# A change to a kernel

A Trainium2 kernel in raw Bass. Each change is traced through the code before it is run; then its result is given, and at the end why.

## The inputs

From the reference program:

~~~python
D_MODEL = 1024
BATCH = 1
SEQ = 512
DEPTH = 1
MEM_LEN = 256
HG_HEADS = 4
HG_DK = 128
HG_DV = 128
HG_WIDTH = HG_HEADS * HG_DV
HG_CHUNK = 64
SG_GROUPS = 4
SG_DIM = 128
SG_WIDTH = SG_GROUPS * SG_DIM
SG_CHUNK = 128
MIX_WIDTH = HG_WIDTH + SG_WIDTH
IN_WIDTH = 4 * HG_WIDTH + 2 * SG_WIDTH
X_HEADS = 4
X_HEAD_DIM = D_MODEL // X_HEADS
D_FF = 2816
ALPHA = (2.0 * DEPTH) ** 0.25
BETA = (8.0 * DEPTH) ** -0.25
LN_EPS = 1e-5
HEAD_DIM = 64
N_Q_HEADS = 8
N_KV_HEADS = 2
Q_PER_KV = N_Q_HEADS // N_KV_HEADS
ATTN_WIDTH = N_Q_HEADS * HEAD_DIM
KV_WIDTH = N_KV_HEADS * HEAD_DIM
ROPE_PAIRS = HEAD_DIM // 4
ROPE_THETA = 10000.0
Q_BLOCK = 128
POOL_WINDOWS = (2, 4, 8, 16)
N_POOL_GROUPS = len(POOL_WINDOWS)
POOL_WIDTH = D_MODEL - ATTN_WIDTH
POOL_GROUP_DIM = POOL_WIDTH // N_POOL_GROUPS
MIX_WIDTH_2 = ATTN_WIDTH + POOL_WIDTH
IN_WIDTH_2 = ATTN_WIDTH + 2 * KV_WIDTH + POOL_WIDTH
D_FF_2 = ((8 * D_MODEL // 3 + 255) // 256) * 256
GRID_W = 64
EPS = 1e-6
def setup_inputs(seed=0):
    out = dict(first_inputs(seed))
    for name, value in second_inputs(seed + 1).items():
        if name != "x":
            out[name + "_2"] = value
    return out
def setup_inputs(seed=0):
    import zlib
    import numpy as np
    out = dict(_drawn_inputs(seed))
    spreads = {}
    factors = {'ln1_b': 4.378,
     'hg_norm_g': 4.742,
     'sg_ln_g': 6.535,
     'sg_ln_b': 8.0,
     'sg_b_s': 4.916,
     'ln2_b': 5.184,
     'mem_ln_g': 8.0,
     'mem_ln_b': 8.0,
     'ln3_b': 5.337,
     'ln4_b': 5.355,
     'q_norm_g_2': 8.0,
     'k_norm_g_2': 8.0,
     'pool_b_2': 5.959,
     'pool_scale_2': 2.829,
     'norm2_g_2': 3.077}
    for name, (base, spread) in spreads.items():
        noise = np.random.default_rng([zlib.crc32(name.encode()), seed]).standard_normal(out[name].shape)
        drawn = base * np.exp(spread * noise) if base else spread * noise
        out[name] = __import__('jax').numpy.asarray(drawn.astype(out[name].dtype))
    for name, factor in factors.items():
        out[name] = (out[name] * factor).astype(out[name].dtype)
    return out
~~~

## The kernel

This version passes the check below. Parts that the changes do not touch are left out, as marked.

~~~python
from contextlib import ExitStack
import numpy as np
import concourse.bass as bass
from concourse import mybir
F32 = mybir.dt.float32
F32R = mybir.dt.float32r
I32 = mybir.dt.int32
ACT = mybir.ActivationFunctionType
ALU = mybir.AluOpType
AX = mybir.AxisListType
P = 128
T = 512
D = 1024
KD = D // P
TT = T // P
# ... lines 16 to 20 left out
XH = 4
QH = 8
HD = 64
# ... lines 24 to 33 left out
COLS = (slice(0, HALF), slice(HALF, T))
# ... lines 35 to 40 left out
def shape_constants():
# ... lines 42 to 46 left out
    mats[C_HEAD] = (i[:, None] // HD == i[None, :] // HD) / HD
    q = HD // 4
# ... lines 49 to 53 left out
    for g in range(2):
        for d in range(P):
            mats[C_DUP0 + g, g * HD + d % HD, d] = 1.0
# ... lines 57 to 68 left out
    for d in range(P):
        ang[d] = (row if (d % HD) < HD // 2 else col) * freq[d % q]
# ... lines 71 to 78 left out
def build(nc, A, out):
    ctx = ExitStack()
    with ctx:
        def sem(name):
            return ctx.enter_context(nc.semaphore(name))
# ... lines 84 to 91 left out
        bank = [ctx.enter_context(nc.psum_tensor(f"bank{i}", [P, T], F32)) for i in range(8)]
        res = sb("res", [P, KD, T])
        ahi = sb("ahi", [P, KD, T], F32R)
        squares = sb("squares", [P, KD, T], at=top[0])
        alo = sb("alo", [P, KD, T], F32R)
# ... lines 97 to 103 left out
        small = sb("small", [P, 64])
# ... lines 105 to 112 left out
        def region(start):
            at = [arena + start]
            def take(name, shape, dt=F32):
                t = sb(name, shape, dt, at=at[0])
                at[0] += int(np.prod(shape[1:])) * 4
                return t
            return take
        KB = 1024
        take = region(0)
# ... lines 122 to 129 left out
        WORK = 16 * KB
        take = region(WORK)
        hid = take("hid", [P, max(PARTS), 2, T], F32R)
        hhi, hlo = hid[:, :, 0, :], hid[:, :, 1, :]
        take = region(WORK)
        xin = take("xin", [P, TT, D])
        take = region(WORK + 92 * KB)
        vrow = take("vrow", [P, P])
        wsin = take("wsin", [P, SG, P])
        take = region(WORK)
# ... lines 140 to 156 left out
        take = region(0)
# ... lines 158 to 164 left out
        take = region(WORK)
        memin = take("memin", [P, MT, D])
        mhi = take("mhi", [P, KD, MEM], F32R)
        mlo = take("mlo", [P, KD, MEM], F32R)
        mval = take("mval", [P, MVAL, MEM])
        kx = take("kx", [P, KD, MEM])
        vx = take("vx", [P, MT, D])
        vxt = take("vxt", [P, 2, MEM])
        take = region(WORK + 48 * KB)
        qx = take("qx", [P, KD, T])
        take = region(WORK)
        px = take("px", [P, 2, TT, MEM])
        pxT = take("pxT", [P, 2, MT, T])
        take = region(WORK)
        sst = take("sst", [P, QH, T], F32R)
        skv = take("skv", [P, 2, T])
# ... lines 181 to 187 stand in the diff
        rope = take("rope", [P, 2, T])
# ... lines 189 to 194 stand in the diff
        r3 = take("r3", [P, T])
        pa = take("pa", [P, T + 16])
        pb = take("pb", [P, T + 16])
        take = region(WORK + 32 * KB)
        ob = take("ob", [P, 2, TT, P])
        assert ARENA >= WORK + 94 * KB + 512, ARENA
        ident = mats[:, C_ID, :]
        def vcol(row):
            return vecs[:, row:row + 1]
        S_LB, S_OML, S_E0, S_E1, S_EPS5, S_EPS6, S_NM, S_SM, S_RI = 0, 4, 8, 12, 16, 17, 20, 28, 36
        class Phase:
            def __init__(self, name, kind, base, K, n, src):
                self.name, self.kind, self.base, self.K, self.n, self.src = name, kind, base, K, n, src
        phases, blocks = {}, []
        def add(name, kind, K, n, src):
# ... lines 210 to 233 left out
        add("out2", "lin", KD, KD, lambda j: cols(A["w_out_2"][0], 0, KD, j))
# ... lines 235 to 248 left out
        act_dve = sem("operand_tile_by_dve")
# ... lines 250 to 294 left out
            def link(ins):
                n[0] += 1
                ins.then_inc(s, 1)
                eng.wait_ge(s, n[0])
            return link
        POOL, DVE = 0, 1
        DVE_SPLITS = ("out", "mk", "mv", "xq", "xo", "in2", "out2")
# ... lines 302 to 306 left out
        for b in range(len(blocks)):
            own = (lo_pool, lo_dve)[lo_owner(b)]
            LO[b] = own, 1 + sum(x[0] is own for x in LO.values())
# ... lines 310 to 325 left out
        def split_hi(eng, b):
# ... lines 327 to 329 left out
            eng.copy(whi[:, b % 4, 0:n], wraw[:, b % RAW, 0:n]).then_inc(hi_ready, 1)
# ... lines 331 to 369 left out
        def multiply_two(eng, ph, xhi, xlo, width, ready, before=None, order=None):
# ... lines 371 to 420 left out
        MAKERS = {"f1": [DVE] * KD, "out": [DVE, POOL] * (KD // 2), "xq": [DVE] * KD, "xo": [DVE] * KD, "out2": [DVE] * KD}
# ... lines 422 to 425 left out
        HALF_MAKERS = [DVE, POOL] * (KD // 2)
# ... lines 427 to 434 left out
        def low_half(norm, h, k):
            own = HALF_MAKERS[k]
            return (HALVED[norm].lo_pool, HALVED[norm].lo_dve)[own].at(
                h * HALF_MAKERS.count(own) + HALF_MAKERS[:k + 1].count(own))
# ... lines 439 to 445 left out
        def operand(layer, k):
            n = [0, 0]
            for name, makers in MAKERS.items():
                for i, m in enumerate(makers):
                    n[m] += 1
                    if name == layer and i == k:
                        return (act_pool, act_dve)[m], n[m]
# ... lines 453 to 507 left out
        s_mul = sem("spatial_gated")
        s_mv = sem("mem_var")
        s_mr = sem("mem_rstd")
        s_mn = sem("mem_normed")
        s_mT = sem("mem_transposed")
        s_ma = sem("mem_affine")
        s_mh = sem("mem_hi")
        s_ml = sem("mem_lo")
        s_vxT = sem("mem_values_transposed")
        s_kv = sem("mem_kv_copied")
        s_sc = sem("scores")
        s_nm = sem("score_maxima")
        s_pe = sem("probabilities")
        s_pn = sem("probabilities_normed")
        s_pT = sem("probabilities_transposed")
        s_pcd = sem("probabilities_copied_dve")
# ... lines 524 to 529 stand in the diff
        s_hrs = sem("head_rstd")
        s_hn = sem("head_normed")
        s_hrot = sem("head_rotated")
        s_hr = sem("head_roped")
        s_sth = sem("queries_hi_stacked")
        s_stl = sem("queries_lo_stacked")
        s_kh = sem("keys_hi")
        s_dup = sem("keys_doubled")
        s_dupc = sem("keys_copied")
        s_svT = sem("self_values_transposed")
        s_pool = sem("pooled")
        s_rcn = [sem(f"counts_loaded{i}") for i in range(2)]
        s_pmm = sem("pool_products")
        s_py = sem("pool_out")
        s_pyh = sem("pool_out_hi")
        STEPS = [(h, n) for h in range(HG) for n in range(len(LEVELS) + 1)]
# ... lines 546 to 576 left out
        for g, (at, b) in enumerate(((11, 6), (15, 6), (19, 6), (21, 4))):
# ... lines 578 to 582 left out
            plan[at + 2] += [("bias", g)]
# ... lines 584 to 586 left out
        plan[23] = ([t for t in plan[23] if t[0] != "bias"] + [("silu", h) for h in range(3)]
# ... lines 588 to 598 left out
                eng.wait_ge(s_prod, k + 1)
            else:
                eng.wait_ge(s_mul, k - HG + 1)
        def halves(t, lv):
            return t.rearrange("p (n two c) -> p n two c", two=2, c=1 << lv)
        def in2_dst(j):
            return skv[:, 0, :] if j == 0 else sq[:, j - 1, :] if j < 5 else skv[:, 1, :] if j == 5 else su[:, j - 6, 8:8 + T]
        plan2 = [[] for _ in range(3)] + [
            [("square", 0), ("square", 1)],
            [("rstd", 0), ("rstd", 1), ("square", 2), ("square", 3)],
            [("rope", 0), ("rope", 1), ("rstd", 2), ("rstd", 3), ("square", 4)],
            [("rope", 2), ("rope", 3), ("stack", 1), ("rstd", 4), ("double", 0)],
            [("rope", 4), ("stack", 2), ("stack", 3), ("take_k", 0), ("turn_v", 0)],
            [("stack", 4), ("take_v", 0), ("scores", 0)],
            [("softmax", 0)]]
        DUP_BANK = (5, 4)
# ... lines 615 to 620 stand in the diff
        block = ctx.enter_context(nc.Block())
        @block.sync
        def _(sp):
            def vec_rows(row, ap, n):
                sp.dma_start(vrow[row:row + n, :], ap).then_inc(s_vec, 16)
            sp.dma_start(mats[:, C_ID, :], A["c_mats"][C_ID]).then_inc(s_ident, 16)
            xv = A["x"][0].rearrange("(n p) d -> p n d", p=P)
            for j in range(2):
                load_block(sp, phases["f1_up0"], j)
            for part in range(4):
                at = slice(part * D // 4, (part + 1) * D // 4)
                sp.dma_start(xin[:, :, at], xv[:, :, at]).then_inc(s_x[part], 16)
            for j in range(2, 4):
                load_block(sp, phases["f1_up0"], j)
            sp.dma_start(mats[:, 1:C_N, :], A["c_mats"][1:C_N].rearrange("n p f -> p n f")).then_inc(s_const, 16)
            for row, name in ((V_LN1G, "ln1_g"), (V_LN1B, "ln1_b"), (V_LN2G, "ln2_g"), (V_LN2B, "ln2_b"),
                              (V_MEMG, "mem_ln_g"), (V_MEMB, "mem_ln_b"), (V_LN3G, "ln3_g"), (V_LN3B, "ln3_b"),
# ... lines 638 to 643 left out
            for row, name in ((V_QN, "q_norm_g_2"), (V_KN, "k_norm_g_2")):
                for half in range(2):
                    sp.dma_start(vrow[row:row + 1, half * HD:(half + 1) * HD], A[name]).then_inc(s_vec, 16)
# ... lines 647 to 669 left out
            sp.wait_ge(*operand("out", KD - 1))
# ... lines 671 to 689 left out
            for j in range(4):
                load_block(sp, phases["out2"], j)
            for n in range(2, 4):
                load_counts(n)
            for j in range(4, KD):
                load_block(sp, phases["out2"], j)
# ... lines 696 to 702 left out
        def _(act):
# ... lines 704 to 717 left out
            def square_tile(ph, norm, j, h=None):
                s, at = HALVED[norm], slice(0, T) if h is None else COLS[h]
# ... lines 720 to 729 left out
            def rstd_half(norm, h):
# ... lines 731 to 737 left out
                link(act.activation(rstd[:, at], src, ACT.Ln, bias=small[:, eps:eps + 1]))
                act.activation(square_half_mean(norm, h), rstd[:, at], ACT.Exp, scale=-0.5).then_inc(s.rstd.sem, 1)
            def affine(norm, h, k):
# ... lines 741 to 743 left out
                if norm != "ln4":
                    act.activation(ahi[:, k, at], res[:, k, at], ACT.Identity, bias=b, scale=g).then_inc(s.hi.sem, 1)
                act.activation(res[:, k, at], res[:, k, at], ACT.Identity, bias=b, scale=g).then_inc(s.normed.sem, 1)
# ... lines 747 to 750 left out
            def cast(norm, h, k):
                s, at = HALVED[norm], COLS[h]
                act.wait_ge(*s.scaled.at(8 * h + k + 1))
                act.copy(ahi[:, k, at], scaled_tile(k)[:, at]).then_inc(s.hi.sem, 1)
# ... lines 755 to 838 left out
            def norm_tail(norm, between=None):
# ... lines 840 to 842 left out
                link(act.activation(rstd[:, :], var[:, 1, :], ACT.Ln, bias=small[:, S_EPS5:S_EPS5 + 1]))
                act.activation(square_mean_of(norm), rstd[:, :], ACT.Exp, scale=-0.5).then_inc(rstd_ready, 1)
                for k in range(KD):
                    act.wait_ge(scaled, k + 1)
                    g, b = vcol(NORMS[norm][1] + k), vcol(NORMS[norm][2] + k)
                    act.activation(ahi[:, k, :], res[:, k, :], ACT.Identity, bias=b, scale=g).then_inc(hi_act, 1)
                    act.activation(res[:, k, :], res[:, k, :], ACT.Identity, bias=b, scale=g).then_inc(normed, 1)
# ... lines 850 to 871 left out
            for k in range(KD):
                act.wait_ge(s_xT, k + 1)
                act.copy(ahi[:, k, :], bank[4 + k % 4][:, :])
                act.copy(res[:, k, :], bank[4 + k % 4][:, :]).then_inc(s_xhi, 1)
                if k == 4:
                    split_hi(act, 2)
            def bound_exps():
                act.wait_ge(s_vecs, 2)
                act.activation(small[:, S_E0:S_E0 + 8], small[:, S_E0:S_E0 + 8], ACT.Exp).then_inc(s_lbe, 1)
            ffn("f1", lambda ph: layer_norm_halves(ph, phases["in"], "ln1"), bound_exps)
            def mixer(kind, n):
                if kind == "forget":
                    wait_in(act, FZ0 + n)
                    link(act.activation(cum[:, n, :], mk[:, n, :], ACT.Sigmoid))
                    act.activation(mk[:, n, :], mk[:, n, :], ACT.Sigmoid, scale=-1.0).then_inc(s_sig, 1)
                elif kind == "logs":
                    use_logs()
                    for h in range(HG):
                        act.wait_ge(s_fg, h + 1)
                        act.activation(cum[:, h, :], cum[:, h, :], ACT.Ln).then_inc(s_lf, 1)
                elif kind == "level" and n in NTH:
                    e = NTH[n]
                    act.wait_ge(s_arg, e + 1)
                    act.activation(dec[:, e % DEC, :], dec[:, e % DEC, :], ACT.Exp).then_inc(s_dexp, 1)
                elif kind == "ends":
# ... lines 897 to 900 left out
                    act.activation(eb[:, :], cum[:, n, :], ACT.Exp).then_inc(s_ebd, 1)
                    act.wait_ge(s_kd, n + 1)
                    act.activation(kend[:, :], kend[:, :], ACT.Exp).then_inc(s_kde, 1)
# ... lines 904 to 906 left out
                elif kind == "normed":
                    act.wait_ge(s_oss, n + 1)
                    link(act.activation(ors[:, :], bank[7][:, :], ACT.Ln, bias=small[:, S_EPS5:S_EPS5 + 1]))
                    act.activation(ors[:, :], ors[:, :], ACT.Exp, scale=-0.5).then_inc(s_ors, 1)
# ... lines 911 to 914 left out
                elif kind == "centre":
                    act.wait_ge(s_sgv, n + 1)
                    link(act.activation(sgr[:, :], sgmv[:, :, 1], ACT.Ln, bias=small[:, S_EPS5:S_EPS5 + 1]))
                    act.activation(sgr[:, :], sgr[:, :], ACT.Exp, scale=-0.5).then_inc(s_sgr, 1)
# ... lines 919 to 929 left out
            for n, k in enumerate(OUT_TILES):
# ... lines 931 to 933 left out
                act.copy(ahi[:, k, :], mixed(k)).then_inc(hi_act, 1)
            use_logs()
            for j in range(KD):
                hi_stream(phases["out"], j)
                square_res(j, phases["out"])
                if j == MEM_AT:
                    act.wait_ge(s_mv, 1)
                    link(act.activation(mrs[:, :], mmv[:, :, 1], ACT.Ln, bias=small[:, S_EPS5:S_EPS5 + 1]))
                    act.activation(mrs[:, :], mrs[:, :], ACT.Exp, scale=-0.5).then_inc(s_mr, 1)
                if j == MEM_AT + 1:
                    for k in range(KD):
                        act.wait_ge(s_ma, k + 1)
                        act.copy(mhi[:, k, :], mval[:, k % MVAL, :]).then_inc(s_mh, 1)
# ... lines 947 to 952 left out
            def cross_exp(h):
                for t in range(TT):
# ... lines 955 to 957 left out
                    i = act.activation(px[:, h % 2, t, :], bank[2 * (h % 2) + t // 2][:, (t % 2) * MEM:(t % 2 + 1) * MEM],
                                       ACT.Exp, bias=small[:, S_NM + 4 * (h % 2) + t:S_NM + 4 * (h % 2) + t + 1],
                                       accum_out=small[:, S_SM + 4 * (h % 2) + t:S_SM + 4 * (h % 2) + t + 1])
                    i.then_inc(s_pe, 1)
            def attended_hi(h):
                for d in range(2):
                    act.wait_ge(s_pv, 2 * h + d + 1)
                    act.copy(ahi[:, 2 * h + d, :], bank[6 + d][:, :]).then_inc(s_ah, 1)
            cross_exp(0)
            for h in range(XH):
                if h >= 2:
                    attended_hi(h - 2)
                if h + 1 < XH:
                    cross_exp(h + 1)
                act.wait_ge(s_pT, 2 * h + 2)
                if h >= 2:
                    act.wait_ge(s_pv, 2 * (h - 1))
                act.copy(pxT[:, h % 2, 1, :], bank[5][:, :]).then_inc(s_pca, 1)
            attended_hi(XH - 2)
            attended_hi(XH - 1)
            layer_norm_halves(phases["xo"], phases["f2_up0"], "ln3")
            ffn("f2", lambda ph: two_norms_halves(ph, phases["in2"]))
            def self_exp(h, t):
                n = TT * h + t
                if h >= QH:
                    return
                act.wait_ge(s_nm, 2 * XH + n + 1)
# ... lines 985 to 992 stand in the diff
                    act.activation(r1[:, j % 2, :], in2_dst(j), ACT.Square).then_inc(s_hsq, 1)
                elif kind == "rstd":
                    act.wait_ge(s_hss, j + 1)
                    link(act.activation(r2[:, j % 2, :], bank[4 + j % 2][:, :], ACT.Ln, bias=small[:, S_EPS6:S_EPS6 + 1]))
                    act.activation(r2[:, j % 2, :], r2[:, j % 2, :], ACT.Exp, scale=-0.5).then_inc(s_hrs, 1)
                elif kind == "stack":
                    act.wait_ge(s_hr, j + 1)
                    for n in range(2):
                        own = slice(HD * n, HD * n + HD)
                        act.copy(sst[own, 2 * (j - 1) + n, :], in2_dst(j)[own, :]).then_inc(s_sth, 1)
                elif kind == "take_k":
                    for g in range(2):
                        act.wait_ge(s_dup, g + 1)
                        act.copy(khi[:, g, :], bank[DUP_BANK[g]][:, :]).then_inc(s_kh, 1)
                elif kind == "softmax":
                    for t in range(TT):
                        self_exp(0, t)
            for j, tasks in enumerate(plan2):
                for task in tasks:
                    prepare(*task)
                if j:
                    hi_stream(phases["in2"], j)
            def take_transposed(h, st):
                act.wait_ge(s_pT, 2 * XH + TT * h + st + 1)
# ... lines 1017 to 1031 stand in the diff
                    act.copy(ahi[:, 4 + POOL_ORDER[n], :], po[:, n % 2, :]).then_inc(s_pyh, 1)
                take_transposed(h, 1)
                self_exp(h + 1, 2)
# ... lines 1035 to 1040 stand in the diff
        @block.gpsimd
        def _(pool):
            link = linker(pool, pool_chain)
            def lo_stream(ph, j):
                pool_weights(pool, ph.base + j + AHEAD)
            def low(norm, h, k):
                s, at = HALVED[norm], COLS[h]
                if HALF_MAKERS[k] == POOL:
                    pool.wait_ge(*(s.normed if norm in ("ln1", "ln3") else s.hi).at(8 * h + k + 1))
                    src = res[:, k, at] if norm in ("ln1", "ln3") else scaled_tile(k)[:, at]
                    pool.tensor_tensor(alo[:, k, at], src, ahi[:, k, at], ALU.subtract).then_inc(s.lo_pool.sem, 1)
            def tail(ph, nx, norm):
                for j in range(6):
                    lo_stream(ph, j)
                if norm == "rms1":
                    lo_stream(ph, 6)
# ... lines 1057 to 1077 left out
            link(pool.memset(small[:, S_EPS5:S_EPS5 + 1], LN_EPS))
            link(pool.memset(small[:, S_EPS6:S_EPS6 + 1], RMS_EPS))
# ... lines 1080 to 1108 left out
            for n, k in enumerate(OUT_TILES):
                if by("out", n) == POOL:
                    pool.wait_ge(hi_act, n + 1)
                    pool.tensor_tensor(alo[:, k, :], mixed(k), ahi[:, k, :], ALU.subtract).then_inc(act_pool, 1)
# ... lines 1113 to 1125 left out
            for n, g in enumerate(POOL_ORDER):
# ... lines 1127 to 1140 left out
                link(pool.tensor_tensor(src[:, 8:8 + T], src[:, 8:8 + T], rcnt[:, n % 2, :], ALU.mult))
                pool.tensor_tensor(su[:, n, 8:8 + T], src[:, 8:8 + T], su[:, n, 8:8 + T], ALU.subtract).then_inc(s_pool, 1)
            tail(phases["out2"], phases["f3_up0"], "rms2")
            ffn("f3", None)
        @block.vector
        def _(dve):
# ... lines 1147 to 1154 left out
            def hidden(ph, j, t0, scale):
# ... lines 1156 to 1160 left out
                dve.scalar_tensor_tensor(out=hval[:, tile % 2, :], in0=gate[:, tile % 2, :], scalar=scale,
                                         in1=bank_of(ph, j)[:, :], op0=ALU.mult, op1=ALU.mult).then_inc(value_done, 1)
# ... lines 1163 to 1165 left out
            def add_res(ph, j, scale):
                wait_block(dve, ph, j)
                dve.scalar_tensor_tensor(out=res[:, j, :], in0=res[:, j, :], scalar=scale,
                                         in1=bank_of(ph, j)[:, :], op0=ALU.mult, op1=ALU.add).then_inc(bank_free, 1)
# ... lines 1170 to 1178 left out
            def norm_tail(norm, between=None):
# ... lines 1180 to 1185 left out
                def lo(k):
                    if k >= 0:
                        dve.wait_ge(normed, k + 1)
                        dve.tensor_tensor(alo[:, k, :], res[:, k, :], ahi[:, k, :], ALU.subtract).then_inc(act_dve, 1)
                for k in range(KD):
                    if k:
                        link(dve.tensor_tensor(res[:, k, :], res[:, k, :], mean_of(norm), ALU.subtract))
                    dve.tensor_tensor(res[:, k, :], res[:, k, :], square_mean_of(norm), ALU.mult).then_inc(scaled, 1)
# ... lines 1194 to 1197 left out
            def add_half(ph, norm, j, h, scale):
# ... lines 1199 to 1203 left out
                i = dve.scalar_tensor_tensor(out=res[:, j, at], in0=res[:, j, at], scalar=scale,
                                             in1=bank_of(ph, j)[:, at], op0=ALU.mult, op1=ALU.add)
# ... lines 1206 to 1209 left out
            def sum_tile(norm, j, h=None):
                s, at = HALVED[norm], slice(0, T) if h is None else COLS[h]
# ... lines 1212 to 1227 left out
            def scale_tile(norm, h, k):
                s, at = HALVED[norm], COLS[h]
                dve.wait_ge(*s.rstd.at(h + 1))
                dve.tensor_tensor(res[:, k, at], res[:, k, at], square_half_mean(norm, h), ALU.mult).then_inc(s.scaled.sem, 1)
# ... lines 1232 to 1234 left out
            def rescale(norm, h, k):
# ... lines 1236 to 1241 left out
                dve.scalar_tensor_tensor(out=scaled_tile(k)[:, at], in0=res[:, k, at], scalar=vcol(NORMS[norm][1] + k),
                                         in1=square_half_mean(norm, h), op0=ALU.mult, op1=ALU.mult).then_inc(s.scaled.sem, 1)
            def low(norm, h, k):
                s, at = HALVED[norm], COLS[h]
                if HALF_MAKERS[k] == DVE:
                    dve.wait_ge(*(s.normed if norm in ("ln1", "ln3") else s.hi).at(8 * h + k + 1))
                    src = res[:, k, at] if norm in ("ln1", "ln3") else scaled_tile(k)[:, at]
                    dve.tensor_tensor(alo[:, k, at], src, ahi[:, k, at], ALU.subtract).then_inc(s.lo_dve.sem, 1)
# ... lines 1250 to 1358 left out
            def ffn(name, alpha, scale, last, once=None):
                for part in range(len(PARTS)):
                    ph = phases[f"{name}_up{part}"]
                    t0 = part_tile0(ph.name)
                    for j in range(ph.n):
                        if j % 2:
                            hidden(ph, j, t0, scale)
# ... lines 1366 to 1385 left out
            for k in range(KD):
                dve.wait_ge(s_xhi, k + 1)
                dve.tensor_tensor(alo[:, k, :], res[:, k, :], ahi[:, k, :], ALU.subtract).then_inc(act_dve, 1)
            def vectors():
                dve.wait_ge(s_vT0, 1)
                link(dve.tensor_copy(vecs[:, 0:V_ROWS], bank[4][:, 0:V_ROWS]))
                link(dve.tensor_scalar(vcol(V_QN), vcol(V_QN), HD ** -0.5, None, ALU.mult))
                link(dve.tensor_tensor(small[:, S_LB:S_LB + 4], vecs[:, V_LB:V_LB + 4], vecs[:, V_LB + 4:V_LB + 8], ALU.max))
                dve.tensor_tensor(small[:, S_E0:S_E0 + 4], vecs[:, V_LB:V_LB + 4], small[:, S_LB:S_LB + 4], ALU.subtract).then_inc(s_vecs, 1)
                dve.tensor_tensor(small[:, S_E1:S_E1 + 4], vecs[:, V_LB + 4:V_LB + 8], small[:, S_LB:S_LB + 4], ALU.subtract).then_inc(s_vecs, 1)
# ... lines 1396 to 1401 left out
                link(dve.tensor_tensor(small[:, S_OML:S_OML + 4], small[:, S_E0:S_E0 + 4], small[:, S_E1:S_E1 + 4], ALU.add))
                link(dve.reciprocal(small[:, S_OML:S_OML + 4], small[:, S_OML:S_OML + 4]))
                link(dve.tensor_tensor(small[:, S_LB:S_LB + 4], small[:, S_E0:S_E0 + 4], small[:, S_OML:S_OML + 4], ALU.mult))
                link(dve.tensor_scalar(small[:, S_OML:S_OML + 4], small[:, S_LB:S_LB + 4], -1.0, 1.0, ALU.mult, ALU.add))
            ffn("f1", ALPHA, 0.5, lambda ph: layer_norm_halves(ph, phases["in"], "ln1", 1.0), vectors)
            def level_scale(s):
# ... lines 1408 to 1415 left out
                dve.tensor_tensor(qt[:, e % 2, :].rearrange("p (n c) -> p n c", c=1 << lv), halves(mq[:, h, :], lv)[:, :, 1, :],
                                  d[:, :, 1, :], ALU.mult)
                dve.tensor_tensor(halves(kt[:, e % 2, :], lv)[:, :, 0, :], halves(mk[:, h, :], lv)[:, :, 0, :],
                                  d[:, :, 0, :], ALU.mult).then_inc(s_qk, 1)
# ... lines 1420 to 1435 left out
            def mixer(kind, n):
                if kind == "forget":
                    lb, oml = small[:, S_LB + n:S_LB + n + 1], small[:, S_OML + n:S_OML + n + 1]
                    dve.wait_ge(s_sig, n + 1)
                    link(dve.tensor_scalar(cum[:, n, :], cum[:, n, :], oml, lb, ALU.mult, ALU.add))
                    link(dve.tensor_scalar(cum[:, n, :], cum[:, n, :], 2.0 ** -60, None, ALU.max))
                    dve.tensor_scalar(mk[:, n, :], mk[:, n, :], oml, None, ALU.mult).then_inc(s_fg, 1)
                elif kind == "scan":
                    dve.wait_ge(s_masks, 32)
                    dve.wait_ge(s_lf, n + 1)
                    dve.tensor_tensor_scan(cum[:, n, :], restart[:, :], cum[:, n, :], 0.0, ALU.mult, ALU.add).then_inc(s_cum, 1)
# ... lines 1447 to 1455 left out
                elif kind == "ends":
# ... lines 1457 to 1463 left out
                    link(dve.tensor_tensor(qe[:, :], q, eb[:, :], ALU.mult))
                    dve.wait_ge(s_kde, n + 1)
                    dve.tensor_tensor(kend[:, :], kend[:, :], k[:, 0:3 * P], ALU.mult).then_inc(s_ke, 1)
# ... lines 1467 to 1469 left out
                elif kind == "outputs":
                    dve.wait_ge(s_um, n + 1)
                    link(dve.tensor_copy(state[:, 0, :], bank[7][:, 0:P]))
                    for j in range(1, 3):
                        i = dve.scalar_tensor_tensor(out=state[:, j, :], in0=state[:, j - 1, :],
                                                     scalar=eb[:, (j + 1) * P - 1:(j + 1) * P],
                                                     in1=bank[7][:, j * P:(j + 1) * P], op0=ALU.mult, op1=ALU.add)
# ... lines 1477 to 1479 left out
                elif kind == "normed":
                    dve.wait_ge(s_ors, n + 1)
                    dve.scalar_tensor_tensor(out=mq[:, n, :], in0=bank[6][:, :], scalar=vcol(V_HGN), in1=ors[:, :],
                                             op0=ALU.mult, op1=ALU.mult).then_inc(s_on, 1)
                elif kind == "gate":
                    dve.wait_ge(s_act2, n + 1)
                    dve.wait_ge(s_on, n + 1)
                    dve.tensor_tensor(mq[:, n, :], mq[:, n, :], mg[:, n, :], ALU.mult).then_inc(s_prod, 1)
                elif kind == "centre":
# ... lines 1489 to 1498 left out
                    for t in range(TT):
                        link(dve.tensor_scalar(vn[:, n, t * P:(t + 1) * P], pb_[:, t * P:(t + 1) * P],
                                               sgmv[:, t, 0:1], sgr[:, t:t + 1], ALU.subtract, ALU.mult))
                    v3 = vn[:, n, :].rearrange("p (n f) -> p n f", f=P)
                    dve.wait_ge(s_rows, 48)
                    link(dve.tensor_tensor(v3, v3, row(0, n), ALU.mult))
                    dve.tensor_tensor(v3, v3, row(1, n), ALU.add).then_inc(s_vn, 1)
                elif kind == "bias":
# ... lines 1507 to 1509 left out
                elif kind == "spatial":
                    dve.wait_ge(s_gv, 4 + n + 1)
                    dve.wait_ge(s_so, n + 1)
                    dve.tensor_tensor(mu[:, n, :], mu[:, n, :], mv[:, n, :], ALU.mult).then_inc(s_mul, 1)
# ... lines 1514 to 1530 left out
            for n, k in enumerate(OUT_TILES):
                if n == 5:
                    mixer("gate", 3)
                if by("out", n) == DVE:
                    dve.wait_ge(hi_act, n + 1)
                    dve.tensor_tensor(alo[:, k, :], mixed(k), ahi[:, k, :], ALU.subtract).then_inc(act_dve, 1)
                if n == 0:
                    mixer("bias", 3)
                    mixer("spatial", 3)
            for j in range(KD):
# ... lines 1541 to 1551 left out
                if j == MEM_AT:
                    dve.wait_ge(s_mr, 1)
                    for t in range(MT):
                        dve.tensor_scalar(memin[:, t, :], memin[:, t, :], mmv[:, t, 0:1], mrs[:, t:t + 1],
                                          ALU.subtract, ALU.mult).then_inc(s_mn, 1)
                if j == MEM_AT + 1:
                    for k in range(KD):
# ... lines 1559 to 1561 left out
                        dve.tensor_scalar(mval[:, k % MVAL, :], bank[4 + k // 2][:, (k % 2) * MEM:(k % 2 + 1) * MEM],
                                          vcol(V_MEMG + k), vcol(V_MEMB + k), ALU.mult, ALU.add).then_inc(s_ma, 1)
# ... lines 1564 to 1581 left out
            for j in range(KD):
                wait_block(dve, phases["xq"], j)
                dve.tensor_scalar(qx[:, j, :], bank_of(phases["xq"], j)[:, :], (D // XH) ** -0.5, None, ALU.mult).then_inc(bank_free, 1)
                lo_stream(phases["xq"], j)
            def cross_max(h):
                n0 = S_NM + 4 * (h % 2)
                dve.wait_ge(s_sc, h + 1)
                for half in range(2):
                    dve.tensor_reduce(small[:, n0 + 2 * half:n0 + 2 * half + 2],
                                      bank[2 * (h % 2) + half][:, :].rearrange("p (n m) -> p n m", m=MEM), AX.X, ALU.max,
                                      negate=True).then_inc(s_nm, 1)
            def attended_lo(h):
                for d in range(2):
                    dve.wait_ge(s_ah, 2 * h + d + 1)
                    dve.tensor_tensor(alo[:, 2 * h + d, :], bank[6 + d][:, :], ahi[:, 2 * h + d, :], ALU.subtract).then_inc(act_dve, 1)
            cross_max(0)
            for h in range(XH):
                for t in range(TT):
                    c = 4 * (h % 2) + t
                    if t == 0:
                        dve.wait_ge(s_pe, TT * (h + 1))
                        link(dve.reciprocal(small[:, S_RI + c:S_RI + c + 4], small[:, S_SM + c:S_SM + c + 4]))
                    dve.tensor_scalar(px[:, h % 2, t, :], px[:, h % 2, t, :], small[:, S_RI + c:S_RI + c + 1], None,
                                      ALU.mult).then_inc(s_pn, 1)
                if h + 1 < XH:
                    cross_max(h + 1)
                if h >= 2:
                    attended_lo(h - 2)
                dve.wait_ge(s_pT, 2 * h + 1)
                if h >= 2:
                    dve.wait_ge(s_pv, 2 * (h - 1))
                dve.tensor_copy(pxT[:, h % 2, 0, :], bank[4][:, :]).then_inc(s_pcd, 1)
            attended_lo(XH - 2)
            attended_lo(XH - 1)
            layer_norm_halves(phases["xo"], phases["f2_up0"], "ln3", ALPHA)
            ffn("f2", ALPHA, 0.5, lambda ph: two_norms_halves(ph, phases["in2"], 1.0))
            def self_max(h, t):
                n = TT * h + t
                c = n % 8
                if h >= QH:
# ... lines 1622 to 1641 stand in the diff
                    dve.wait_ge(s_hrs, j + 1)
                    dve.scalar_tensor_tensor(out=x, in0=x, scalar=vcol(V_QN if j else V_KN), in1=r2[:, j % 2, :],
                                             op0=ALU.mult, op1=ALU.mult).then_inc(s_hn, 1)
                elif kind == "rope":
                    dve.wait_ge(s_rope, 32)
                    dve.wait_ge(s_hrot, j + 1)
                    if j:
                        dve.wait_ge(s_hr, j)
                    link(dve.tensor_tensor(r3[:, :], bank[6 + j % 2][:, :], rope[:, 1, :], ALU.mult))
                    link(dve.tensor_tensor(x, x, rope[:, 0, :], ALU.mult))
# ... lines 1652 to 1658 stand in the diff
                        dve.tensor_tensor(klo[:, g, :], bank[DUP_BANK[g]][:, :], khi[:, g, :], ALU.subtract).then_inc(s_dupc, 1)
                elif kind == "stack":
                    for n in range(2):
                        own, other = slice(HD * n, HD * n + HD), slice(HD * (1 - n), HD * (1 - n) + HD)
                        dve.wait_ge(s_sth, 2 * (j - 1) + n + 1)
                        dve.tensor_tensor(sst[other, 2 * (j - 1) + n, :], x[own, :], sst[own, 2 * (j - 1) + n, :],
                                          ALU.subtract).then_inc(s_stl, 1)
            for j, tasks in enumerate(plan2):
                for task in tasks:
# ... lines 1668 to 1673 stand in the diff
                if j:
                    lo_stream(phases["in2"], j)
            def take_transposed(h, st):
                dve.wait_ge(s_pT, 2 * XH + TT * h + st + 1)
# ... lines 1678 to 1694 stand in the diff
                    g = POOL_ORDER[n]
                    dve.tensor_tensor(alo[:, 4 + g, :], po[:, n % 2, :], ahi[:, 4 + g, :], ALU.subtract).then_inc(act_dve, 1)
                if 0 <= h - POOL_AT - 1 < 4:
                    n = h - POOL_AT - 1
                    g = POOL_ORDER[n]
                    dve.wait_ge(s_pmm, n + 1)
                    if n >= 2:
                        dve.wait_ge(*operand("out2", OUT2_TILES.index(4 + POOL_ORDER[n - 2])))
                    dve.tensor_scalar(po[:, n % 2, :], bank[5][:, :], vcol(V_POOLB + g), vcol(V_POOLS + g),
# ... lines 1704 to 1713 stand in the diff
        @block.tensor
        def _(pe):
            def linear(name, ready=None, xhi=ahi, xlo=alo, width=T, after=None, order=None, n=KD):
                ph = phases[name]
                multiply_two(pe, ph, xhi, xlo, width, ready or made(name), order=order)
                for j in range(n):
                    if j >= 2:
                        multiply(pe, ph, j, xhi, xlo, width)
                    if j >= 1 and after:
                        after(j)
            def made(layer):
                return lambda k: operand(layer, k)
            def stats(norm, ph):
                last = KD - 1
                pe.wait_ge(sums_done, SUM_STEPS)
# ... lines 1729 to 1770 left out
            def pair_half(nx, norm, h, between=None):
# ... lines 1772 to 1777 left out
                for k in range(KD):
# ... lines 1779 to 1781 left out
                    for j in range(2):
                        b, o = nx.base + j, bank_of(nx, j)[:, at]
                        pe.matmul(o, whi[:, b % 4, k * P:(k + 1) * P], ahi[:, k, at], start=(k == 0), stop=False)
                        pe.matmul(o, wlo[:, b % RAW, k * P:(k + 1) * P], ahi[:, k, at], start=False, stop=False)
                    pe.wait_ge(*low_half(norm, h, k))
                    for j in range(2):
                        b, o = nx.base + j, bank_of(nx, j)[:, at]
                        mm = pe.matmul(o, whi[:, b % 4, k * P:(k + 1) * P], alo[:, k, at], start=False, stop=(k == KD - 1))
# ... lines 1790 to 1792 left out
            def head(nx, norm, between, middle=None):
                pair_half(nx, norm, 0, between)
                wait_bank(pe, nx, 2)
                multiply_half(nx, 2, 0, ahi, alo)
# ... lines 1797 to 1799 left out
                multiply_half(nx, 3, 0, ahi, alo)
                pair_half(nx, norm, 1)
                for j in range(2, 4):
                    multiply_half(nx, j, 1, ahi, alo).then_inc(block_done, 1)
# ... lines 1804 to 1824 left out
            def ffn(name, last, once=None, before=None):
                for part in range(len(PARTS)):
                    ph = phases[f"{name}_up{part}"]
                    if ph.base == 0:
                        multiply_two(pe, ph, ahi, alo, T, made(name), before)
                    for j in range(0 if part else 2 if ph.base == 0 else 4, ph.n):
                        multiply(pe, ph, j, ahi, alo)
# ... lines 1832 to 1946 left out
            for n, tasks in enumerate(plan):
                if n >= 4:
                    multiply(pe, ph, n, ahi, alo)
# ... lines 1950 to 1978 left out
            def cross_scores(h):
                if h < 2:
                    pe.wait_ge(bank_free, freed(phases["xq"], last_block_in(phases["xq"], 2 * h + 1)))
                else:
                    pe.wait_ge(s_pe, TT * (h - 1))
# ... lines 1984 to 1988 left out
            def cross_turn(h):
                pe.wait_ge(s_pn, TT * (h + 1))
# ... lines 1991 to 1999 left out
            def cross_attend(h):
                pe.wait_ge(s_pcd, h + 1)
                pe.wait_ge(s_pca, h + 1)
                if h:
                    pe.wait_ge(*operand("xo", 2 * h - 1))
                for d in range(2):
# ... lines 2006 to 2008 left out
                    i.then_inc(s_pv, 1)
            cross_scores(0)
            for h in range(XH):
                if h + 1 < XH:
# ... lines 2013 to 2016 left out
            cross_attend(XH - 1)
            linear("xo", n=4)
            one_norm(phases["xo"], phases["f2_up0"], "ln3", ahi, alo)
            ffn("f2", lambda ph: two_norms(ph, phases["in2"]))
            def self_scores(h, t):
                n = TT * h + t
                if h >= QH:
# ... lines 2024 to 2027 left out
                elif n >= TT + 3:
                    pe.wait_ge(s_pe, TT * XH + n - 2)
                q = sst[:, h, t * P:(t + 1) * P]
                pe.matmul(score_bank(n)[:, :], q, khi[:, h // 4, :], start=True, stop=False)
                pe.matmul(score_bank(n)[:, :], q, klo[:, h // 4, :], start=False, stop=True).then_inc(s_sc, 1)
            def prepare(kind, j):
# ... lines 2034 to 2044 left out
                elif kind == "turn_v":
                    pe.wait_ge(bank_free, freed(phases["in2"], 5))
                    pe.wait_ge(s_hr, 4)
                    four(bank[7], skv[:, 1, :], s_svT)
                elif kind == "scores":
                    pe.wait_ge(s_dupc, 2)
                    pe.wait_ge(s_hr, 5)
                    for t in range(TT):
                        if t == TT - 1:
                            pe.wait_ge(s_dupc, 3)
                        self_scores(0, t)
            for j, tasks in enumerate(plan2):
                if j >= 4:
                    multiply(pe, phases["in2"], j, ahi, alo)
                for task in tasks:
# ... lines 2060 to 2066 stand in the diff
                    pe.wait_ge(s_pcd, XH + h + 1)
                elif st == 3:
                    pe.wait_ge(s_pca, XH + 3 * h + 1)
                elif h:
                    pe.wait_ge(s_pca, XH + 3 * (h - 1) + 2 + st)
                for t in range(TT):
# ... lines 2073 to 2088 stand in the diff
                self_scores(h + 1, 0)
                self_scores(h + 1, 1)
                self_turn(h, 0)
                self_turn(h, 1)
                self_scores(h + 1, 2)
                self_attend(h - 1, 0)
                self_attend(h - 1, 1)
                self_scores(h + 1, 3)
                self_turn(h, 2)
                self_turn(h, 3)
                self_attend(h - 1, 2)
                self_attend(h - 1, 3)
                if 0 <= h - POOL_AT < 4:
                    n = h - POOL_AT
                    pe.wait_ge(s_pool, n + 1)
                    if n:
                        pe.wait_ge(s_py, n)
                    pe.matmul(bank[5][:, :], poolw[:, POOL_ORDER[n], :], su[:, n, 8:8 + T], start=True, stop=True).then_inc(s_pmm, 1)
            for st in range(TT):
                self_attend(QH - 1, st)
            linear("out2", order=OUT2_TILES, n=4)
            one_norm(phases["out2"], phases["f3_up0"], "rms2", ahi, alo)
# ... lines 2111 to 2124 left out
~~~

## The check

Each version is built for the chip and then run in the instruction-level simulator with its race detector on. The run must end, and the outputs must be finite and agree with the reference within bounds. A version can fail by a data race, a semaphore race, a deadlock, NaN or inf, wrong values, a read of memory that it has not written, or a refusal by the build. The simulator fills memory that was never written with NaN and refuses most reads of bytes that still belong to an earlier tile.

## Change 1, to the kernel above

~~~diff
--- before.py
+++ after.py
@@ -181,7 +181,7 @@
         su = take("su", [P, 4, T + 16])
         khi = take("khi", [P, 2, T], F32R)
         klo = take("klo", [P, 2, T], F32R)
-        sv = take("sv", [P, TT, P])
+        sv = take("sv", [P, TT, 5, HD])
         ps = take("ps", [P, 2, TT, T])
         psT = take("psT", [P, 2, TT, T])
         sq = psT[:, 0, :, :]
@@ -189,6 +189,9 @@
         poolw = take("poolw", [P, 4, P])
         rcnt = take("rcnt", [P, 2, T])
         po = rope
+        take = region(WORK + 84 * KB)
+        rinv = take("rinv", [P, 2, T])
+        ao = take("ao", [P, 2, T])
         take = region(0)
         r1 = take("r1", [P, 2, T])
         r2 = take("r2", [P, 2, T])
@@ -524,6 +527,7 @@
         s_pca = sem("probabilities_copied_act")
         s_pv = sem("attended")
         s_ah = sem("attended_hi")
+        s_si = sem("sums_inverted")
         s_rope = sem("rope_loaded")
         s_hsq = sem("head_squares")
         s_hss = sem("head_square_sums")
@@ -615,6 +619,8 @@
         def score_bank(n):
             return bank[(5, 4, 6, 7)[n] if n < TT else n % 3]
         POOL_AT = 2
+        def rows_of(h):
+            return slice(HD * (h % 2), HD * (h % 2) + HD), slice(HD * (1 - h % 2), HD * (1 - h % 2) + HD)
         OUT2_TILES = [0, 7, 1, 6, 5, 2, 4, 3]
         def last_block_in(ph, b):
             return max(j for j in range(ph.n) if bank_number(ph, j) == b)
@@ -985,8 +991,7 @@
                 if t == 0 and h >= 2:
                     act.wait_ge(s_pT, 2 * XH + TT * (h - 1))
                 c = S_NM + n % 8
-                act.activation(ps[:, h % 2, t, :], score_bank(n)[:, :], ACT.Exp, bias=small[:, c:c + 1],
-                               accum_out=small[:, S_SM + n % 8:S_SM + n % 8 + 1]).then_inc(s_pe, 1)
+                act.activation(ps[:, h % 2, t, :], score_bank(n)[:, :], ACT.Exp, bias=small[:, c:c + 1]).then_inc(s_pe, 1)
             def prepare(kind, j):
                 if kind == "square":
                     act.wait_ge(bank_free, freed(phases["in2"], j))
@@ -1017,15 +1022,24 @@
                 if h >= 2:
                     act.wait_ge(s_pv, 2 * XH + h - 1)
                 act.copy(psT[:, h % 2, st, :], bank[3 + st % 2][:, :]).then_inc(s_pca, 1)
+            def invert_sums(h):
+                own, other = rows_of(h)
+                act.wait_ge(s_pv, 2 * XH + h + 1)
+                if h >= 2:
+                    act.wait_ge(s_pn, TT * XH + h - 1)
+                link(act.activation(rinv[other, h % 2, :], bank[6 + h % 2][other, :], ACT.Ln))
+                act.activation(rinv[own, h % 2, :], rinv[other, h % 2, :], ACT.Exp, scale=-1.0).then_inc(s_si, 1)
             def attended_hi(h):
                 if h % 2:
-                    act.wait_ge(s_pv, 2 * XH + h + 1)
-                    act.copy(ahi[:, h // 2, :], bank[6 + (h // 2) % 2][:, :]).then_inc(s_ah, 1)
+                    act.wait_ge(s_pn, TT * XH + h + 1)
+                    act.copy(ahi[:, h // 2, :], ao[:, (h // 2) % 2, :]).then_inc(s_ah, 1)
             for h in range(QH):
+                self_exp(h + 1, 0)
                 if h >= 2:
-                    attended_hi(h - 2)
-                self_exp(h + 1, 0)
+                    invert_sums(h - 2)
                 self_exp(h + 1, 1)
+                if h >= 3:
+                    attended_hi(h - 3)
                 if 0 <= h - POOL_AT - 1 < 4:
                     n = h - POOL_AT - 1
                     act.wait_ge(s_py, n + 1)
@@ -1035,6 +1049,9 @@
                 self_exp(h + 1, 3)
                 take_transposed(h, 2)
                 take_transposed(h, 3)
+            invert_sums(QH - 2)
+            invert_sums(QH - 1)
+            attended_hi(QH - 3)
             attended_hi(QH - 1)
             scale_norm_halves(phases["out2"], phases["f3_up0"], "rms2")
             ffn("f3", None)
@@ -1622,20 +1639,10 @@
                     return
                 dve.wait_ge(s_sc, XH + n + 1)
                 dve.tensor_reduce(small[:, S_NM + c:S_NM + c + 1], score_bank(n)[:, :], AX.X, ALU.max, negate=True).then_inc(s_nm, 1)
-            def self_normalise(h, t):
-                n = TT * h + t
-                c = n % 8
-                if h >= QH:
-                    return
-                dve.wait_ge(s_pe, TT * XH + n + 1)
-                link(dve.reciprocal(small[:, S_RI + c:S_RI + c + 1], small[:, S_SM + c:S_SM + c + 1]))
-                dve.tensor_scalar(ps[:, h % 2, t, :], ps[:, h % 2, t, :], small[:, S_RI + c:S_RI + c + 1], None, ALU.mult).then_inc(s_pn, 1)
             def prepare(kind, j):
                 if kind == "softmax":
                     for t in range(TT):
                         self_max(0, t)
-                        if t:
-                            self_normalise(0, t - 1)
                     return
                 x = in2_dst(j)
                 if kind == "rstd":
@@ -1652,7 +1659,7 @@
                     dve.tensor_tensor(x, x, r3[:, :], ALU.add).then_inc(s_hr, 1)
                 elif kind == "take_v":
                     dve.wait_ge(s_svT, 1)
-                    dve.tensor_copy(sv[:, :, :], bank[7][:, :].rearrange("p (n f) -> p n f", f=P)).then_inc(s_dupc, 1)
+                    dve.tensor_copy(sv[:, :, 1:5:2, :], bank[7][:, :].rearrange("p (n g f) -> p n g f", g=2, f=HD)).then_inc(s_dupc, 1)
                 elif kind == "take_k":
                     for g in range(2):
                         dve.wait_ge(s_kh, g + 1)
@@ -1668,6 +1675,7 @@
                     prepare(*task)
                 wait_block(dve, phases["in2"], j)
                 if j == 6:
+                    link(dve.memset(sv[:, :, 0:5:2, :], 1.0))
                     link(dve.memset(su[:, :, 0:8], 0.0))
                     link(dve.memset(su[:, :, 8 + T:16 + T], 0.0))
                 dve.tensor_copy(in2_dst(j), bank_of(phases["in2"], j)[:, :]).then_inc(bank_free, 1)
@@ -1678,17 +1686,22 @@
                 if h >= 2:
                     dve.wait_ge(s_pv, 2 * XH + h - 1)
                 dve.tensor_copy(psT[:, h % 2, st, :], bank[3][:, :]).then_inc(s_pcd, 1)
+            def divide(h):
+                own, other = rows_of(h)
+                dve.wait_ge(s_si, h + 1)
+                dve.tensor_tensor(ao[own, (h // 2) % 2, :], bank[6 + h % 2][own, :], rinv[own, h % 2, :], ALU.mult).then_inc(s_pn, 1)
             def attended_lo(h):
                 if h % 2:
                     dve.wait_ge(s_ah, 2 * XH + h // 2 + 1)
-                    dve.tensor_tensor(alo[:, h // 2, :], bank[6 + (h // 2) % 2][:, :], ahi[:, h // 2, :],
+                    dve.tensor_tensor(alo[:, h // 2, :], ao[:, (h // 2) % 2, :], ahi[:, h // 2, :],
                                       ALU.subtract).then_inc(act_dve, 1)
             for h in range(QH):
-                self_normalise(h, TT - 1)
                 self_max(h + 1, 0)
                 self_max(h + 1, 1)
                 if h >= 2:
-                    attended_lo(h - 2)
+                    divide(h - 2)
+                if h >= 3:
+                    attended_lo(h - 3)
                 if 0 <= h - POOL_AT - 2 < 4:
                     n = h - POOL_AT - 2
                     dve.wait_ge(s_pyh, n + 1)
@@ -1704,10 +1717,10 @@
                                       ALU.add, ALU.mult).then_inc(s_py, 1)
                 take_transposed(h, 0)
                 self_max(h + 1, 2)
-                self_normalise(h + 1, 0)
-                self_normalise(h + 1, 1)
                 self_max(h + 1, 3)
-                self_normalise(h + 1, 2)
+            divide(QH - 2)
+            divide(QH - 1)
+            attended_lo(QH - 3)
             attended_lo(QH - 1)
             scale_norm_halves(phases["out2"], phases["f3_up0"], "rms2", 1.0)
             ffn("f3", 1.0, 1.0, None)
@@ -2060,7 +2073,7 @@
                     prepare(*task)
             def self_turn(h, st):
                 if st == 0:
-                    pe.wait_ge(s_pn, TT * XH + TT * (h + 1))
+                    pe.wait_ge(s_pe, TT * XH + TT * (h + 1))
                     if h == 0:
                         pe.wait_ge(bank_free, freed(phases["in2"], last_block_in(phases["in2"], 3)))
                 if st == 2:
@@ -2073,16 +2086,15 @@
                     i = pe.transpose(bank[3 + st % 2][:, t * P:(t + 1) * P], ps[:, h % 2, t, st * P:(st + 1) * P], ident)
                 i.then_inc(s_pT, 1)
             def self_attend(h, st):
-                p0 = HD * (h % 2)
                 if h < 0:
                     return
                 if st == 0:
                     pe.wait_ge(s_pcd, XH + h + 1)
                     pe.wait_ge(s_pca, XH + 3 * (h + 1))
-                    if h >= 4 and h % 2 == 0:
-                        pe.wait_ge(*operand("out2", OUT2_TILES.index(h // 2 - 2)))
-                i = pe.matmul(bank[6 + (h // 2) % 2][p0:p0 + HD, :], sv[:, st, HD * (h // 4):HD * (h // 4) + HD],
-                              psT[:, h % 2, st, :], start=(st == 0), stop=(st == TT - 1))
+                    if h >= 2:
+                        pe.wait_ge(s_pn, TT * XH + h - 1)
+                n = 2 * (h // 4) + (h + 1) % 2
+                i = pe.matmul(bank[6 + h % 2][:, :], sv[:, st, n:n + 2, :], psT[:, h % 2, st, :], start=(st == 0), stop=(st == TT - 1))
                 if st == TT - 1:
                     i.then_inc(s_pv, 1)
             for h in range(QH):
~~~

### Trace

Step 1, hunks in order.
- `sv` becomes `[P, TT, 5, HD]`; `rinv` and `ao` are new at WORK + 84 KB.
- `s_si` and `rows_of` are new; `OUT2_TILES` is only a context line.
- ACT: `self_exp` loses `accum_out`; `invert_sums` is new; `attended_hi` reads `ao` and moves from `h - 2` to `h - 3`; the tail grows.
- DVE: `self_normalise` is removed; `take_v` fills slots 1 and 3 of `sv`; a memset fills slots 0, 2, 4 with 1.0; `divide` is new; `attended_lo` reads `ao` and moves to `h - 3`; the tail grows.
- PE: `self_turn` waits on `s_pe`; `self_attend` writes all of bank 6 + h % 2, with a new wait on `s_pn`.

Step 2, space. From WORK in bytes: sst 16384, skv 20480, su 28928, khi 33024, klo 37120, sv (4·5·64·4 = 5120) 42240, ps 58624, psT 75008, rope 79104, poolw 81152, rcnt 85248. The new region starts at 86016, so rcnt clears it by 768 bytes. rinv ends at 90112 and ao at 94208, which is 92 KB, below the asserted 94 KB + 512. The tiles of the attention do not overlap. How far `hid` reaches depends on PARTS, which is not printed.

Step 3, contents of `sv`. Slots are ones, v0, ones, v1, ones. `n = 2 * (h // 4) + (h + 1) % 2`: h = 0 gives slots 1, 2 (v0, ones), so rows 0–63 are values and rows 64–127 are sums; `rows_of(0)` calls 0–63 own. h = 1 gives slots 0, 1, with own 64–127. h = 4 gives 3, 4; h = 7 gives 2, 3. All match. The memset at `j == 6` is linked and precedes `take_v`, whose `s_dupc` increment is the third; PE waits `s_dupc, 3`. Every byte read is written first. The stationary operand is two adjacent 64-column slots, 128 columns; the output is 512 fp32, one bank.

Step 4, legality. The Ln reads PSUM on ACT in the other half and writes the same half of `rinv`; the Exp goes from one 64-row half to the other, and is linked behind the Ln. `divide` has one PSUM input and one SBUF input on the same rows; the Trainium skill's PSUM page allows one PSUM tensor input to VectorE. The sums are at least 1 since the row maximum is subtracted, so Ln is finite.

Step 5, was the removed `self_normalise` carrying an order? It made DVE wait on `s_pe` before overwriting `small[S_NM + n % 8]`. Now `self_max` for n waits `s_sc, XH + n + 1`, and PE issues score n only after `s_pe, TT * XH + n - 2`, that is, after exp n - 3. The column's previous reader is n - 8, so it is finished. `ps[:, h % 2]` is rewritten only after `s_pT, 2 * XH + TT * (h - 1)`. `sq` lies under `psT[:, 0]`: DVE's stack reads precede its `self_max(0, 0)` in a strict FIFO queue, which leads through `s_nm` and `s_pe` to the transposes and the copies. These hold.

Step 6, banks 6 and 7. Head 0's scores for t = 2, 3 used them; `s_pe` ≥ 20 precedes its transposes, so attend(0) is behind those reads. Head 2 rewrites bank 6 after `s_pn` ≥ 17, which is divide(0) (the cross part left 16). divide(0) waited `s_si` ≥ 1, behind the Ln. Head 7 waits 22, divide(5). `rinv` slot h % 2 is rewritten after `s_pn` ≥ 16 + h - 1, divide(h - 2). Ordered.

Step 7, `ao` slots. divide(4) runs at DVE trip 6 and reuses slot 0. attended_lo(1) ran at trip 4, after `s_ah` ≥ 9, so ACT's read is past; DVE's own read stands before take_transposed(4, 0), whose `s_pcd` leads through attend(4) and invert_sums(4) to the `s_si` that divide(4) waits for. divide(6) is in the tail, behind attended_lo(3) at trip 6 by the same chain. Ordered.

Step 8, deadlock? At trip h, ACT's exp(h+1, 0) needs `self_max(h+1, 0)`, which DVE issues before divide(h - 2). invert_sums(h - 2) needs attend(h - 2), in PE trip h - 1. attend(h - 1) in PE trip h needs divide(h - 3), DVE trip h - 1. The tail runs invert(6), invert(7), then attended_hi(5), whose divide(5) was at trip 7. No cycle appears.

Step 9, the order of `act_dve`. `MAKERS["out2"] = [DVE] * KD`, and `operand(layer, k)` returns the count for position k. That k is a position shows in `operand("out2", OUT2_TILES.index(...))`. `OUT2_TILES = [0, 7, 1, 6, 5, 2, 4, 3]`: position 5 is tile 2, needing the 6th increment of this layer. Does DVE still produce in that order?

Before the change, `attended_lo(h - 2)` gave tile 0 at trip 3, tile 1 at 5, tile 2 at 7, tile 3 in the tail. Pool tiles came at trips 4, 5, 6, 7, after it in the trip. Sequence: 0, p0, 1, p1, p2, 2, p3, 3, which is exactly the list, with p0..p3 = 7, 6, 5, 4.

After it, `attended_lo(h - 3)` acts at trip 4 (tile 0) and trip 6 (tile 1); tiles 2 and 3 come in the tail. Sequence: 0, p0, p1, 1, p2, p3, 2, 3. The 6th increment is now p3 at trip 7, and tile 2 is the 7th. The list was not altered.

Step 10, does some other wait cover tile 2? PE reaches `linear("out2", order=OUT2_TILES, n=4)` after attend(7). That waited `s_pcd, XH + 8`, DVE's `take_transposed(7, 0)`, which stands after p3 in trip 7. So six increments are already there. Tiles 0, 7, 1, 6, 5 are covered by this. Tile 2 at position 5 then asks for the 6th increment and passes at once. Yet its `alo[:, 2, :]` is written by `attended_lo(QH - 3)`, which stands after divide(7), and divide(7) waits for ACT's invert of attend(7). PE has nothing holding it for that chain: it passes five tiles of ready operands and reads.

`ahi[:, 2, :]` from `attended_hi(QH - 3)` likewise sits after invert_sums(7) on ACT. Of the counts that PE waits for here, DVE's 7th is the first behind it. The body of `multiply_two` is left out, but `linear` passes `ready or made(name)`, and the printed scheme carries no other semaphore to PE for these tiles. Tile 4 at position 6 waits for the 7th and is merely late; tile 3 at position 7 is right.

Step 11, DVE's own `po` waits. n = 3 at trip 6 waits position 3, the 4th increment, tile 1, issued earlier in trip 6. n = 2 at trip 5 waits for the 2nd, p0. Neither blocks. The banks of out2's blocks against divide(7) cannot be followed in the printed lines.

Step 12, weighing. Layout, arithmetic and bank reuse hold. The lasting fault is that `attended_lo` and `attended_hi` moved one trip later while `OUT2_TILES`, which maps positions to tiles, stayed. PE's read of tile 2 of `ahi` and `alo` is unordered against their writes. Stale values from in2's operand would follow, but those bytes were written, so the race is what is met first. The forecast is a data race on the operand tile 2 of out2.

Verdict before the run: it fails with a data race (chance of passing: 5 in 100).

### Result

The version failed with a data race.

~~~text
RaceCondition: Single-core race (core 0)
READ(ahi_50) without proper synchronization with prior op WRITE(ahi_50) which is Activation instruction #701, but this READ is only synchronized with Activation instructions through #696.
Prior Instruction I-2443 : ACT TensorCopy wait:S[probabilities_normed]>=22 out=[dt.float32r@ahi_50_set+1024:[[4096, 128], [1, 512]]] in=[dt.float32@ao_121_set:[[1024, 128], [1, 512]]]  update:S[attended_hi]++1
Current Instruction I-13658 :  PE Matmult wait:S[operand_tile_by_dve]>=34 out=[dt.float32@bank2_set:[[512, 128], [1, 512]]] in=[dt.float32r@ahi_50_set+1024:[[4096, 128], [1, 512]], dt.float32r@whi_55_set+2304:[[4096, 128], [1, 128]]] start_tensor_calc=False stop_tensor_calc=False tile_size=(128, 128) tile_position=(0, 0) 
~~~

## Trying a fix

Steps 9 and 10 found it: PE's wait at 34 is 28 plus the 6 of position 5, while tile 2 (ahi offset 1024, ACT #701) comes seventh. The repair can give OUT2_TILES DVE's production order, which mends tiles 1, 6 and 4 and the po waits too.

~~~diff
--- before.py
+++ after.py
@@ -622,5 +622,5 @@
         def rows_of(h):
             return slice(HD * (h % 2), HD * (h % 2) + HD), slice(HD * (1 - h % 2), HD * (1 - h % 2) + HD)
-        OUT2_TILES = [0, 7, 1, 6, 5, 2, 4, 3]
+        OUT2_TILES = [0, 7, 6, 1, 5, 4, 2, 3]
         def last_block_in(ph, b):
             return max(j for j in range(ph.n) if bank_number(ph, j) == b)
~~~

DVE makes tiles 0, 7, 6, 1, 5, 4, 2, 3, so tile 2 now waits for 35, behind its high and low halves. The po waits ask for the second and third increments, both already issued, so no deadlock arises. The first block is in bank 2, which the attention has finished with. The remaining risk is a hidden fault in left-out lines, such as another use of the old order or a bank of a later block; it seems small. Chance of passing: 88 in 100.

The patched version passed the check.

The run confirms the reordered list; nothing of the change is given up and no order beyond each tile's own increment is added, so it cures the fault. It was not run on a chip. "mends tiles 1, 6 and 4 and the po waits too" is too broad: tiles 6 and 4 and the `po` wait of n = 3 were only late, and that of n = 2 was right. The message shows bank 2 for one of the first two blocks of out2; that it is the first block, and where the later blocks lie, rests on left-out lines.

## Why change 1 failed

The rule comes from the code: `operand` returns a count by position, so DVE must increment `act_dve` in the order of `OUT2_TILES`, unless another wait covers each tile that comes later than its position's count. Before the change it did, so each position's count stood behind the low half, and through `s_ah` or `s_pyh` behind ACT's high half. A chip would be harmed: engines synchronize only through semaphores (the Trainium skill's architecture page), so PE could multiply an old tile 2.

The trace in hindsight. The forecast was right, by the true cause. Steps 9 and 10 decided it: the changed production order, then the check that `s_pcd, XH + 8` covers six increments and so not tile 2.

Step 10 rested on the left-out body of `multiply_two`; the message settles that the position's count is used. Step 9 took the pool tiles as 7, 6, 5, 4 although `POOL_ORDER` is left out; the list of the patched version fits it. The out2 banks of step 11 and the extent of `hid` in step 2 were left open; no fault in either showed in the patched version's check.

To carry over. When a producer on one engine moves to another trip of a loop, and consumers wait on one shared counter by position in a list, write out the new increment order and compare it entry by entry with that list. An entry produced before its count is only waited for too long, unless that count can come only after the waiter itself, which would be a deadlock; for each entry produced after its count, see whether another wait covers it.
